# A change to a kernel

A Trainium2 kernel in raw Bass. Each change is traced through the code before it is run; then its result is given, and at the end why.

## The inputs

From the reference program:

~~~python
D_MODEL = 1024
BATCH = 1
SEQ = 512
DEPTH = 2
MEM_LEN = 256
N_EVEN = (DEPTH + 1) // 2
N_ODD = DEPTH // 2
MIX_WIDTH = D_MODEL
EPS = 1e-6
Q_BLOCK = 128
HGRN_DIM = 128
HGRN_WIDTH = MIX_WIDTH // 2
HGRN_HEADS = HGRN_WIDTH // HGRN_DIM
HGRN_CHUNK = 64
DIFF_WIDTH = MIX_WIDTH - HGRN_WIDTH
DIFF_HEADS = 4
DIFF_V_DIM = DIFF_WIDTH // DIFF_HEADS
DIFF_QK_DIM = DIFF_V_DIM // 2
FOX_WIDTH = MIX_WIDTH // 2
FOX_HEADS = 8
FOX_DIM = FOX_WIDTH // FOX_HEADS
CONV_CH = MIX_WIDTH - FOX_WIDTH
CONV_WIDTH = 31
XATTN_HEADS = 4
XATTN_DIM = D_MODEL // XATTN_HEADS
D_FF = 2816
EVEN_IN = 4 * HGRN_WIDTH + 3 * DIFF_WIDTH
EVEN_SPLITS = [HGRN_WIDTH, 2 * HGRN_WIDTH, 3 * HGRN_WIDTH, 4 * HGRN_WIDTH,
               4 * HGRN_WIDTH + DIFF_WIDTH, 4 * HGRN_WIDTH + 2 * DIFF_WIDTH]
ODD_IN = 3 * FOX_WIDTH + FOX_HEADS + 2 * CONV_CH
ODD_SPLITS = [FOX_WIDTH, 2 * FOX_WIDTH, 3 * FOX_WIDTH, 3 * FOX_WIDTH + FOX_HEADS,
              3 * FOX_WIDTH + FOX_HEADS + CONV_CH]
~~~

The reference program's inputs, by name, type and shape:

~~~text
x: float32 [1, 512, 1024]
mem: float32 [1, 256, 1024]
ffn_norm_pre: float32 [2, 2, 1024]
ffn_norm_post: float32 [2, 2, 1024]
ffn_w_gate: float32 [2, 2, 1024, 2816]
ffn_w_up: float32 [2, 2, 1024, 2816]
ffn_w_down: float32 [2, 2, 2816, 1024]
mix_norm_pre: float32 [2, 1024]
mix_norm_post: float32 [2, 1024]
even_w_in: float32 [1, 1024, 3584]
even_w_out: float32 [1, 1024, 1024]
hgrn_lb_logits: float32 [1, 512]
hgrn_norm_g: float32 [1, 512]
diff_lambda: float32 [1, 4, 64]
diff_norm_g: float32 [1, 512]
odd_w_in: float32 [1, 1024, 2568]
odd_w_out: float32 [1, 1024, 1024]
fox_f_bias: float32 [1, 8]
conv_w: float32 [1, 31, 512]
conv_b: float32 [1, 512]
conv_ln_g: float32 [1, 512]
conv_ln_b: float32 [1, 512]
xattn_norm_pre: float32 [2, 1024]
xattn_norm_post: float32 [2, 1024]
mem_norm_g: float32 [2, 1024]
xattn_w_q: float32 [2, 1024, 1024]
xattn_w_kv: float32 [2, 1024, 2048]
xattn_w_o: float32 [2, 1024, 1024]
~~~

## The kernel

This version passes the check below. Parts that the changes do not touch are left out, as marked.

~~~python
import math
from collections import Counter
import numpy as np
import concourse.bass as bass
from concourse import mybir
D = 1024
SEQ = 512
MEM = 256
FF = 2816
DEPTH = 2
assert (DEPTH + 1) // 2 == 1
P = 128
KT = D // P
TT = SEQ // P
MT = MEM // P
EPS = 1e-6
KV_GROUPS = 2 * D // 256
GC = 512
PK = 2
RAW_SLOTS = 4
SPLIT_SLOTS = 4
LOOKAHEAD = 3
HEAD = 128
HALF = SEQ // 2
FOX_HEADS = 8
CONV_W = 31
CONV_T = 4
FF_PASSES = ((0, 6), (6, 5))
NEG = -1e30
FFN_PRE, FFN_POST, MIX_PRE, MIX_POST, X_PRE, X_POST = 0, 32, 64, 80, 96, 112
MEM_G, HGRN_G, DIFF_G, CONV_B, LN_G, LN_B, CONV_TAPS = 128, 144, 148, 152, 156, 160, 164
N_VEC = CONV_TAPS + CONV_W * CONV_T
# ... lines 33 to 47 left out
EVEN_COLS = [("a_f", 512), ("a_q", 0), ("a_g", 1536), ("a_i", 1024), ("b_q", 2048), ("b_k", 2560), ("b_v", 3072)]
# ... lines 49 to 52 left out
def build(nc, A, out):
    f32, f32r, bf16, i8 = mybir.dt.float32, mybir.dt.float32r, mybir.dt.bfloat16, mybir.dt.int8
    ALU, ACT, AX = mybir.AluOpType, mybir.ActivationFunctionType, mybir.AxisListType
    MUL, ADD, SUB = ALU.mult, ALU.add, ALU.subtract
    LAM_INIT = 0.8 - 0.6 * math.exp(-0.3 * 0)
    FLOAT = 4
    top = [(int(nc.sbuf_base) + 511) // 512 * 512]
    def place(name, shape, dt=f32, at=None, size=FLOAT):
        n = (int(np.prod(shape[1:])) * size + 31) // 32 * 32
        if at is None:
            at = top[0]
            top[0] += n
        assert at + n <= nc.sbuf_usable_end, (name, at + n - nc.sbuf_usable_end)
        return nc.alloc_sbuf_tensor_at(name, shape, dt, offset=at)
    NB = 4 * SEQ
# ... lines 68 to 76 left out
    memT = place("memT", [P, KT, MEM])
    ring_at = top[0]
    ring = place("ring", [P, 4, SEQ])
    rsb = place("rsb", [P, SEQ])
    ident = place("ident", [P, P])
    ones = place("ones", [P, P])
    vec = place("vec", [P, N_VEC])
    neg_half = place("neg_half", [P, 16])
    var = place("var", [P, 16])
    rstd = place("rstd", [P, 16])
# ... lines 87 to 90 left out
    lam = place("lam", [P, 8])
    tile_decay = place("tile_decay", [P, 4, TT])
    fbias = place("fbias", [FOX_HEADS, 8])
    head_sel = place("head_sel", [FOX_HEADS, FOX_HEADS, P], f32r)
    ident_bf = place("ident_bf", [P, P], bf16, size=2)
    causal_neg = place("causal_neg", [P, P], bf16, size=2)
# ... lines 97 to 104 stand in the diff
    head_sel_f = place("head_sel_f", [FOX_HEADS, FOX_HEADS, P], f32, at(7 * NB + 128))
    position = place("position", [4, SEQ], f32, at(7 * NB + 1152))
    slope = place("slope", [4, 8], f32, at(7 * NB + 1664))
    x_in = place("x_in", [P, TT, D], f32, y_at)
    square_sum = place("square_sum", [P, SEQ], f32, at(11520))
    out_rows = place("out_rows", [P, TT, D], f32, at(0))
# ... lines 111 to 143 left out
    m_hi = [place(f"m_hi{n}", [P, KT, MEM], f32r, x_at + c * NB * FLOAT) for n, c in enumerate((1, 2))]
    m_lo = place("m_lo", [P, KT, MEM], f32r, x_at + 3 * NB * FLOAT)
    x_k = [place(f"x_k{n}", [P, KT, MEM], f32, at(c)) for n, c in enumerate((2 * NB, UN + 5 * NB + 2560))]
    x_v = [place(f"x_v{n}", [P, MT, D], f32, at(c)) for n, c in enumerate((4 * NB, UN))]
    x_q = [place(f"x_q{n}", [P, KT, SEQ], f32, at(c)) for n, c in enumerate((5 * NB, UN + NB))]
    x_probs = [even_probs, (place("x_probs1", [P, 2, 2, SEQ], f32, at(9216)),
                            place("x_probsT1", [P, 2 * TT, P], f32, at(11264)))]
    PS = nc.alloc_psum_tensor("ps", [P, 8, 512], f32)
    flat = lambda t: t.rearrange("p a b -> p (a b)")
# ... lines 153 to 167 stand in the diff
        "h_squared", "h_added", "h_summed", "ring_squared", "ring_summed"))
    var_ready, rstd_ready, mean_ready, spread_ready, spread_used = map(sem, (
        "var_ready", "rstd_ready", "mean_ready", "spread_ready", "spread_used"))
    gate_scaled, up_scaled, gate_silu, product_ready, mid_hi_ready, mid_lo_ready = map(sem, (
        "gate_scaled", "up_scaled", "gate_silu", "product_ready", "mid_hi_ready", "mid_lo_ready"))
    half_bank_done, y_ready, y_copied, proj_ready, v_ready, y_mixed = map(sem, (
        "half_bank_done", "y_ready", "y_copied", "proj_ready", "v_ready", "y_mixed"))
    scores_ready, negmax_ready, exp_done, probs_ready = map(sem, (
        "scores_ready", "negmax_ready", "exp_done", "probs_ready"))
    probsT_ready, probsT_copied, o_ready, o_copied = map(sem, (
        "probsT_ready", "probsT_copied", "o_ready", "o_copied"))
    head_scaled, kv_copied = sem("head_scaled"), sem("kv_copied")
    softplus_ready, level_diff, level_exp, level_ready, level_scores, level_merged = map(sem, (
        "softplus_ready", "level_diff", "level_exp", "level_ready", "level_scores", "level_merged"))
    decay_ready, cross_ready, cross_scores, cross_copied, cum_ready, cum_hi_ready, cum_lo_ready = map(sem, (
        "decay_ready", "cross_ready", "cross_scores", "cross_copied", "cum_ready", "cum_hi_ready", "cum_lo_ready"))
    sigmoid_ready, conv_ready, conv_added, conv_summed, conv_centred, conv_scaled = map(sem, (
        "sigmoid_ready", "conv_ready", "conv_added", "conv_summed", "conv_centred", "conv_scaled"))
    y_silu = sem("y_silu")
    out_copied, last_out_copied = sem("out_copied"), sem("last_out_copied")
# ... lines 188 to 194 left out
    TOKENS = [slice(0, HALF), slice(HALF, SEQ)]
# ... lines 196 to 220 left out
        free, last = 4 * (group % 2), 4 * ((group + 1) % 2)
        return (free, free + 2, last, free)[t]
    class Engine:
# ... lines 224 to 227 left out
        def run(self, ins, s=None, n=1):
            s = self.chain if s is None else s
            self.made[s.name] += n
            ins.then_inc(s, n)
            self.last = (s, self.made[s.name])
        def own(self):
            self.eng.wait_ge(*self.last)
        def await_(self, s, n=1):
            self.seen[s.name] += n
            self.eng.wait_ge(s, self.seen[s.name])
# ... lines 238 to 241 left out
    def half_bank(bank, half, b):
        return PS[:, bank + 2 * half + b, :].rearrange("p (a n) -> p a n", n=HALF)
    block_ctx = nc.Block()
# ... lines 245 to 273 stand in the diff
            def halves(slot):
                for i in range(2):
                    yield raw[:, slot, i, :], w[(k0 + i) * P:(k0 + i + 1) * P, c0:c0 + GC]
            return halves
        def gate_and_up(l, j, kp, c0):
            def halves(slot):
                for i, name in enumerate(("ffn_w_gate", "ffn_w_up")):
                    w = A[name][l, j].rearrange("(k p) n -> p k n", p=P)
                    yield raw[:, slot, :, i * 256:(i + 1) * 256], w[:, 2 * kp:2 * kp + 2, bass.ds(c0, 256)]
            return halves
        def four_rows(w, k0, c0):
            def halves(slot):
                dst = raw[:, slot].rearrange("p a (b n) -> p (a b) n", n=256)
                src = w.rearrange("(k p) n -> p k n", p=P)
# ... lines 288 to 290 left out
        def forget_rows(w, c0):
            def halves(slot):
                dst = raw[:, slot].rearrange("p a (b n) -> p (a b) n", n=P)
                src = w.rearrange("(k p) n -> p k n", p=P)
                for i in range(2):
                    yield dst[:, 4 * i:4 * i + 4, :], src[:, 4 * i:4 * i + 4, c0:c0 + P]
            return halves
        piece = 0
        for kind, l, arg, ng, np_ in STAGES:
            if kind == "gate_up":
                j, n = arg
                first = straight_groups(ng)
# ... lines 303 to 308 stand in the diff
                        for kp in range(4):
                            load(piece + 4 * (first + q) + kp, 2 * i,
# ... lines 311 to 313 left out
            for g in range(ng):
                for kp in range(group_pieces(kind, g, np_)):
                    if kind == "down":
                        j, n = arg
                        src = two_rows(A["ffn_w_down"][l, j], 2 * FF_PASSES[n][0] + 2 * kp, g * GC)
                    elif kind == "kv":
                        src = four_rows(A["xattn_w_kv"][l], 4 * kp, g * 256)
                    elif kind == "even_in":
                        src = two_rows(A["even_w_in"][l // 2], 2 * kp, EVEN_COLS[g][1])
                    elif kind == "odd_in":
                        name, c0 = ODD_COLS[g]
                        w = A["odd_w_in"][l // 2]
                        src = forget_rows(w, c0) if name == "c_f" else two_rows(w, 2 * kp, c0)
                    else:
                        w = {"mix_out": A["even_w_out" if l % 2 == 0 else "odd_w_out"][l // 2],
                             "xq": A["xattn_w_q"][l], "xo": A["xattn_w_o"][l]}[kind]
                        src = two_rows(w, 2 * kp, g * GC)
# ... lines 331 to 333 left out
        for t in range(TT):
            sp.wait_ge(*((out_copied, t + 1) if t < TT - 1 else (last_out_copied, 1)))
            sp.dma_start(out[0, t * P:(t + 1) * P, :], out_rows[:, t, :]).then_inc(stored, 16)
        sp.wait_ge(stored, 16 * TT)
    @block.gpsimd
    def _(pool):
        E = Engine(pool, pool_step)
# ... lines 341 to 350 left out
        pool.wait_ge(*E.last).then_inc(consts_ready, 1)
        def power(n, c0=0):
            E.await_(var_ready)
            E.run(g.tensor_tensor(rstd[:, c0:c0 + n], var[:, c0:c0 + n], neg_half[:, 0:n], ALU.pow), rstd_ready)
        def make_tables():
# ... lines 356 to 368 left out
            for n, L in enumerate(LEVELS):
# ... lines 370 to 378 left out
                E.own()
                E.run(g.tensor_copy(level_mask[:, n, :], level_f[:]))
                E.own()
            E.run(g.tensor_copy(level_mask[:, len(LEVELS), :], ident[:]), tables_ready)
        def split(base):
            slot = base % RAW_SLOTS
            pool.wait_ge(hi_made, base + 1)
# ... lines 386 to 392 stand in the diff
                if k == 1 or k % 2 == 0:
                    E.await_(h_squared)
                if k > 1:
                    E.own()
                E.run(g.tensor_tensor(y[:, 0, :], y[:, 0, :], y[:, k, :], ADD), h_added)
        def add_result_squares():
            n = E.made[ring_summed.name]
            E.await_(ring_squared)
            for k in range(1, ADDED):
                E.await_(ring_squared)
                first = ring[:, n % 4, :] if k == 1 else square_sum[:]
                if k > 1:
                    E.own()
                E.run(g.tensor_tensor(square_sum[:], first, ring[:, (n + k) % 4, :], ADD), ring_summed,
                      2 if k == 1 else 1)
            E.made[ring_summed.name] += KT - ADDED
            E.seen[ring_squared.name] += KT - ADDED
        products = 0
        for kind, l, arg, ng, np_ in STAGES:
            base_piece = E.piece
            E.piece += sum(group_pieces(kind, g_, np_) for g_ in range(ng))
# ... lines 414 to 419 stand in the diff
                    pool.wait_ge(up_scaled, n)
                    g.tensor_tensor(up[:], gate[:], up[:], MUL).then_inc(product_ready, 1)
# ... lines 422 to 454 left out
    def _(act):
        E = Engine(act, scalar_step)
        a = nc.scalar.activation
        def split(base, g=0):
            slot = base % RAW_SLOTS
            act.wait_ge(raw_full[slot], 32 * (base // RAW_SLOTS + 1) + 32 * g)
            act.wait_ge(pieces_used, base + 1 + 4 * g)
            a(flat(whi[:, slot]), flat(raw[:, slot]), ACT.Copy).then_inc(hi_made, 1)
# ... lines 463 to 466 left out
        def open_pair(half, j, gain):
            for k in (2 * j, 2 * j + 1):
                E.await_(h_ready)
                E.run(a(xhi[:, k, TOKENS[half]], h[:, k, TOKENS[half]], ACT.Copy,
                        scale=vec[:, gain + k:gain + k + 1]), xhi_ready)
        def square_pair(half, j):
            E.run(a(y[:, 2 * j:2 * j + 2, TOKENS[half]], h[:, 2 * j:2 * j + 2, TOKENS[half]], ACT.Square), h_squared)
        def open_second(gain):
            for j in range(KT // 2):
                square_pair(0, j)
            for j in range(KT // 2):
                open_pair(1, j, gain)
                square_pair(1, j)
        def close_squares(kind, bank, half):
            for b in range(2):
                rows = y[:, 4 + 2 * b:6 + 2 * b, TOKENS[half]]
# ... lines 483 to 525 left out
        def memory_input(l):
            for k in range(KT):
                E.run(a(m_hi[l % 2][:, k, :], memT[:, k, :], ACT.Copy,
                        scale=vec[:, MEM_G + l * KT + k:MEM_G + l * KT + k + 1]), m_hi_ready)
        def attention(n_steps, nk_of, n_blocks, o_copy, buffers=fox_probs, meanwhile=None, kv_layer=None):
# ... lines 531 to 533 left out
            for i in range(n_steps + 2):
# ... lines 535 to 545 left out
                if i >= 2:
                    E.await_(o_ready)
                    dst, src = o_copy(i - 2)
# ... lines 549 to 555 left out
                if kv_layer is not None:
# ... lines 557 to 561 left out
                        E.run(a(k, PS[:, 7, :].rearrange("p (a n) -> p a n", n=256), ACT.Copy), kv_copied)
                if meanwhile is not None:
# ... lines 564 to 569 stand in the diff
                E.own()
# ... lines 571 to 584 stand in the diff
            early = from_h(kind, arg)
            if kind == "kv":
                continue
            if kind == "gate_up":
                def body(base, g, n, tile, skip_split=False):
                    for kp in range(4):
                        if not (skip_split and kp == 0):
                            split(base + kp + LOOKAHEAD, g)
# ... lines 593 to 703 left out
            if kind == "odd_in":
# ... lines 705 to 716 left out
                for c in range(CONV_T):
                    E.await_(conv_scaled)
                    E.run(a(y[:, 4 + c, :], conv[:, c, :], ACT.Silu, scale=vec[:, LN_G + c:LN_G + c + 1],
                            bias=vec[:, LN_B + c:LN_B + c + 1]), y_silu)
                    E.own()
                    input_hi(4 + c)
            if kind == "xq":
                attention(8, lambda i: MEM, lambda i: 2 * MT,
                          lambda i: (y[:, 4 * (i // TT):4 * (i // TT) + 4, i % TT * P:(i % TT + 1) * P],
                                     PS[:, 6 + i % 2, :].rearrange("p (a j) -> p a j", j=P)),
                          x_probs[l % 2], lambda i: input_hi(i - TT - 2) if i >= TT + 2 else None)
                E.own()
# ... lines 729 to 735 stand in the diff
        E = Engine(dve, vector_step)
        v = nc.vector
        def split(base, g=0):
            slot = base % RAW_SLOTS
            dve.wait_ge(hi_made, base + 1 + 4 * g)
            v.tensor_tensor(flat(wlo[:, slot]), flat(raw[:, slot]), flat(whi[:, slot]).bitcast(f32),
                            SUB).then_inc(lo_made, 1)
# ... lines 743 to 748 left out
        def input_stats(bank, by_token=False):
# ... lines 750 to 752 left out
            if by_token:
                dve.wait_ge(rstd_ready, E.seen[rstd_ready.name])
# ... lines 755 to 762 left out
        def open_lo(half, j, gain):
            toks = TOKENS[half]
            for k in (2 * j, 2 * j + 1):
                E.await_(xhi_ready)
                E.run(v.scalar_tensor_tensor(out=xlo[:, k, toks], in0=h[:, k, toks],
                                             scalar=vec[:, gain + k:gain + k + 1],
                                             in1=xhi[:, k, toks].bitcast(f32), op0=MUL, op1=SUB), xlo_ready)
# ... lines 770 to 775 left out
        def close_sublayer(kind, l, arg, bank, n, next_gain):
            gain = post_gain(kind, l, arg)
            opens = next_gain is not None
            def evict(half):
                if kind != "down":
                    return
                for b in range(2):
# ... lines 783 to 786 left out
                    rows = y[:, 4 + 2 * b:6 + 2 * b, TOKENS[half]]
# ... lines 788 to 794 left out
            def scale(half, j):
                if j == 0:
                    E.await_(spread_ready)
                rows = y[:, 2 * j:2 * j + 2, TOKENS[half]]
                by = PS[:, bank + 2 * half + 1, 0:HALF].unsqueeze(1).broadcast_to([P, 2, HALF])
                E.run(v.tensor_tensor(rows, rows, by, MUL), spread_used if j == KT // 2 - 1 else None)
                scaled[half, j] = E.last
            def add(half, j):
                dve.wait_ge(*scaled[half, j])
                for k in (2 * j, 2 * j + 1):
                    hk = h[:, k, TOKENS[half]]
                    E.run(v.scalar_tensor_tensor(out=hk, in0=y[:, k, TOKENS[half]],
                                                 scalar=vec[:, gain + k:gain + k + 1], in1=hk, op0=MUL, op1=ADD), h_ready)
# ... lines 808 to 815 left out
            scale(0, 0)
            scale(0, 1)
            add(0, 0)
            split_next()
            add(0, 1)
# ... lines 821 to 835 stand in the diff
            if opens:
                split(E.piece + LOOKAHEAD)
            scale(1, 0)
            scale(1, 1)
            add(1, 0)
            add(1, 1)
            lo(1, 0)
            scale(1, 2)
# ... lines 844 to 849 left out
        def attention(n_steps, nk_of, differential, buffers=fox_probs, meanwhile=None, with_kv=False):
            probs, _ = buffers
            for i in range(n_steps + 1):
                if i < n_steps:
                    E.await_(scores_ready)
                    nk = nk_of(i)
                    E.run(v.tensor_reduce(out=negmax[:, i % 2, :], in_=PS[:, 2 * (i % 2):2 * (i % 2) + 2, 0:nk],
                                          axis=AX.X, op=ALU.max, negate=True), negmax_ready)
                if i >= 1:
# ... lines 859 to 864 left out
                    if differential:
                        E.run(v.tensor_scalar(p1, p1, recip[:, j, 1:2], lam[:, 6:7], MUL, MUL))
                        E.own()
                        E.run(v.scalar_tensor_tensor(out=p0, in0=p0, scalar=recip[:, j, 0:1], in1=p1,
                                                     op0=MUL, op1=ADD), probs_ready)
# ... lines 870 to 872 left out
                if meanwhile is not None:
                    meanwhile(i)
                if differential and i >= 1:
                    split(E.piece + LOOKAHEAD - 1 + i)
# ... lines 877 to 905 stand in the diff
                for w, c in ((w, pair + n) for w in range(CONV_W) for n in range(2)):
                    tap = vec[:, CONV_TAPS + CONV_T * w + c:CONV_TAPS + CONV_T * w + c + 1]
                    if w == 0:
                        E.run(v.tensor_scalar(conv[:, c, :], u[:, c, 0:SEQ], tap,
                                              vec[:, CONV_B + c:CONV_B + c + 1], MUL, ADD))
                    else:
                        dve.wait_ge(*last[c])
                        E.run(v.scalar_tensor_tensor(out=conv[:, c, :], in0=u[:, c, w:w + SEQ], scalar=tap,
                                                     in1=conv[:, c, :], op0=MUL, op1=ADD),
                              conv_ready if w == CONV_W - 1 else None)
                    last[c] = E.last
                    yield
        conv_left = conv_steps()
# ... lines 919 to 931 stand in the diff
            stats = from_h(kind, arg)
            other = 4 * ((E.group + 1) % 2)
            if kind == "gate_up":
                def body(base, g, n, tile, with_stats=False, bank=0):
# ... lines 936 to 945 stand in the diff
                        dve.wait_ge(product_ready, n - 1)
                    v.tensor_tensor(gate[:], PS[:, bank:bank + 2, :],
                                    rsb[:].unsqueeze(1).broadcast_to([P, 2, SEQ]), MUL).then_inc(gate_scaled, 1)
                    if started:
                        dve.wait_ge(mid_lo_ready, n - 1)
                    v.tensor_tensor(up[:], PS[:, bank + 2:bank + 4, :],
                                    rsb[:].unsqueeze(1).broadcast_to([P, 2, SEQ]), MUL).then_inc(up_scaled, 1)
                    dve.wait_ge(up_scaled, n).then_inc(bank_free[bank // 4], 1)
                    dve.wait_ge(mid_hi_ready, n)
                    v.tensor_tensor(mid_lo[:, tile, :], up[:], mid_hi[:, tile, :].bitcast(f32),
                                    SUB).then_inc(mid_lo_ready, 1)
# ... lines 957 to 973 left out
            if kind == "even_in":
                E.await_(tables_ready)
# ... lines 976 to 978 left out
            for g in range(straight(kind, ng)):
# ... lines 980 to 1022 left out
                else:
# ... lines 1024 to 1027 left out
                    scale = {"c_q": 0.125}.get(name, 0.0625 if kind == "xq" else None)
# ... lines 1029 to 1049 left out
            if kind == "even_in":
# ... lines 1051 to 1156 left out
                other = 4 * ((E.group + 1) % 2)
# ... lines 1158 to 1162 left out
            if kind == "odd_in":
# ... lines 1164 to 1170 left out
                other = 4 * ((E.group + 1) % 2)
# ... lines 1172 to 1178 left out
                E.seen[rstd_ready.name] += 1
                E.await_(spread_ready)
                for c in range(CONV_T):
                    E.run(v.tensor_tensor(conv[:, c, :], conv[:, c, :], PS[:, other + 2, :], MUL), conv_scaled)
                for k in range(4, KT):
                    input_lo(k)
            if kind == "xq":
                attention(8, lambda i: MEM, False, x_probs[l % 2],
# ... lines 1187 to 1193 stand in the diff
    def _(pe):
        E = Engine(pe, None)
# ... lines 1196 to 1200 left out
        def kv_piece(l, base, i):
            g, kp = divmod(i, 2)
            weights(base + i)
            if kp == 0:
                if g:
                    E.await_(kv_copied)
                else:
                    E.seen[m_lo_ready.name] += KT
                    pe.wait_ge(m_lo_ready, E.seen[m_lo_ready.name])
# ... lines 1210 to 1222 left out
        def spread(bank, c0=0, fresh=True, src=rstd, ready=rstd_ready):
# ... lines 1224 to 1242 left out
        def wait_evicted(group):
            if group >= 2:
                pe.wait_ge(bank_free[group % 2], group // 2)
# ... lines 1246 to 1248 left out
        def half_piece(slot, kp, out_of, src_hi, src_lo, half, starts, stop, by_bank=False):
# ... lines 1250 to 1260 left out
        def result_sums(kind, bank, half):
            if half == 0:
                E.made[ring_summed.name] += ADDED
                pe.wait_ge(ring_summed, E.made[ring_summed.name])
                E.seen[ring_squared.name] += ADDED
            E.await_(ring_squared, 2)
            if kind != "down":
                E.await_(y_copied, 2)
            n = E.made[ring_summed.name]
            tiles = [square_sum[:, TOKENS[half]]] + [ring[:, (n + b) % 4, TOKENS[i]] for b in range(2) for i in range(2)]
            for j, tile in enumerate(tiles):
                for t in range(2):
                    last = mm(PS[:, bank + 2 * half, t:t + 1], tile[:, t * P:(t + 1) * P], ones[:, 0:1],
                              start=j == 0 and t == 0, stop=j == len(tiles) - 1 and t == 1, skip_group_check=True)
            E.run(last, ring_summed, 2)
        def result_spread(bank, half):
            E.await_(rstd_ready)
# ... lines 1278 to 1303 left out
        def first_group(ended):
            base, bank, other = E.piece, 4 * (E.group % 2), 4 * ((E.group + 1) % 2)
# ... lines 1306 to 1308 left out
            for half in range(2):
                for kp in range(4):
# ... lines 1311 to 1315 left out
                        last.then_inc(pieces_used, 1)
                    if half == 0 and kp == 0 and ended is not None:
# ... lines 1318 to 1323 stand in the diff
                        E.run(column_sums(other, 0, y[:, 0, :], True, True), h_summed)
                    if half and kp == 3:
                        wait_read(E.group + 1)
                        spread(other + 1)
# ... lines 1328 to 1372 left out
        def weights(base, g=0):
            pe.wait_ge(lo_made, base + 1 + RAW_SLOTS + 4 * g)
        def feature_major(slot, kp, n_kp, bank, src_hi, src_lo, k_of, n=SEQ):
# ... lines 1376 to 1391 left out
        def forget_gates(slot, bank):
            w = [t[:, slot].rearrange("p a (b n) -> p (a b) n", n=P) for t in (whi, wlo)]
            for k in range(KT):
                last = three(PS[:, bank, :], w[0][:, k, :], w[1][:, k, :], xhi[:, k, :], xlo[:, k, :],
# ... lines 1396 to 1423 stand in the diff
            if kind == "kv":
                continue
            if stats:
                E.seen[xlo_ready.name] += 2 * KT
            elif kind in ("mix_out", "xo"):
                E.seen[xlo_ready.name] += KT
            x_ready = E.seen[xlo_ready.name] - KT
            if kind == "gate_up":
                def body(base, g, group, n):
                    bank = 4 * (group % 2)
                    for kp in range(4):
                        weights(base + kp, g)
                        if kp == 0:
                            pe.wait_ge(bank_free[group % 2], group // 2 + n)
# ... lines 1438 to 1452 stand in the diff
                E.piece += 4 * (ng - first)
                E.group += ng - first
# ... lines 1455 to 1457 left out
            for g in range(straight(kind, ng)):
                wait_banks(E.group)
                if kind == "mix_out" and g == 1:
                    pe.wait_ge(*((head_scaled, KT) if l % 2 == 0 else (conv_scaled, CONV_T)))
                bank = 4 * (E.group % 2)
                other = 4 * ((E.group + 1) % 2)
# ... lines 1464 to 1468 left out
                if ends_sublayer(kind, arg) and g == 1:
# ... lines 1470 to 1473 left out
                    ended = kind
                    continue
                if kind == "mix_out" and l % 2 == 1 and g == 0:
                    E.await_(conv_added, CONV_T - 1)
# ... lines 1478 to 1622 left out
            if kind == "xq":
# ... lines 1624 to 1633 left out
                def pv(i, o):
                    pair = i // TT
                    for m in range(2):
                        for half in range(2):
                            n = 2 * m + half
                            c = (4 * pair + n) * P
                            for kt in range(MT):
                                last = mm(o[:, n * P:(n + 1) * P], x_v[l % 2][:, kt, c:c + P], x_probs[l % 2][1][:, 2 * m + kt, :],
                                          start=kt == 0, stop=kt == MT - 1)
                    return last
                attention(8, qk, lambda i: [(m, kt) for m in range(2) for kt in range(MT)], pv, x_probs[l % 2])
        last_bank = 4 * ((E.group + 1) % 2)
# ... lines 1646 to 1667 stand in the diff
          "diff_norm_g", "odd_w_in", "odd_w_out", "fox_f_bias", "conv_w", "conv_b", "conv_ln_g", "conv_ln_b",
          "xattn_norm_pre", "xattn_norm_post", "mem_norm_g", "xattn_w_q", "xattn_w_kv", "xattn_w_o"]
# ... lines 1670 to 1682 left out
~~~

## The check

Each version is built for the chip and then run in the instruction-level simulator with its race detector on. The run must end, and the outputs must be finite and agree with the reference within bounds. A version can fail by a data race, a semaphore race, a deadlock, NaN or inf, wrong values, a read of memory that it has not written, or a refusal by the build. The simulator fills memory that was never written with NaN and refuses most reads of bytes that still belong to an earlier tile. The race detector takes semaphore waits and drains, with what follows from them, as order. Queue order serves between TensorE's matmuls and transposes, except in the row-tile case below; on another engine it does not order a compute instruction's write after an earlier compute instruction's read, whatever the distance. It also counts as data races, when nothing orders them, two engines on one PSUM bank and 32-partition quadrant, reads included; two matmuls from different row tiles of one tiling mode into one bank and quadrant; and two Pool instructions in which different Q7 cores both read or both write the same 16 partitions, the cores being counted from each operand's start partition. A wait on an engine's compute instruction covers its earlier compute instructions. Most reads of SBUF or PSUM bytes last written under another tensor's name are refused, padding included.

## Change 1, to the kernel above

~~~diff
--- before.py
+++ after.py
@@ -97,8 +97,8 @@
     level_mask = place("level_mask", [P, len(LEVELS) + 1, P], i8, size=1)
     w_at = top[0]
     at = lambda n: w_at + n * FLOAT
-    mem_in = place("mem_in", [P, MT, D], f32, at(0))
-    mem_sq = place("mem_sq", [P, D], f32, at(2048))
+    mem_in = place("mem_in", [P, MT, D], f32, ring_at)
+    mem_sq = place("mem_sq", [P, D], f32, at(7 * NB))
     rows = place("rows", [P, 3, P], f32, at(3072))
     lam_in = place("lam_in", [P, 4, 64], f32, at(3456))
     level_f = place("level_f", [P, P], f32, at(7 * NB))
@@ -153,15 +153,16 @@
     blocks_of = lambda b0, b1: PS[:, b0:b1, :].rearrange("p a (b j) -> p (a b) j", j=P)
     def sem(name):
         return nc.alloc_semaphore(name)
-    x_loaded, mem_loaded, rows_loaded, small_loaded, stored = map(sem, (
-        "x_loaded", "mem_loaded", "rows_loaded", "small_loaded", "stored"))
+    x_loaded = [sem("first_half_loaded"), sem("second_half_loaded")]
+    mem_loaded, rows_loaded, rest_loaded, small_loaded, stored = map(sem, (
+        "mem_loaded", "rows_loaded", "rest_loaded", "small_loaded", "stored"))
     raw_full = [sem(f"raw_full{i}") for i in range(RAW_SLOTS)]
     hi_made, lo_made, pieces_used = map(sem, ("hi_made", "lo_made", "pieces_used"))
     bank_free = [sem("even_banks_free"), sem("odd_banks_free")]
     vector_step, scalar_step, pool_step = map(sem, ("vector_step", "scalar_step", "pool_step"))
-    consts_ready, tables_ready, vec_ready, mem_squared, mem_scaled, memT_ready, lam_exp = map(sem, (
-        "consts_ready", "tables_ready", "vec_ready", "mem_squared", "mem_scaled", "memT_ready", "lam_exp"))
-    transposed = sem("transposed")
+    consts_ready, tables_ready, vec_ready, rest_ready, mem_squared, mem_scaled, memT_ready, lam_exp = map(sem, (
+        "consts_ready", "tables_ready", "vec_ready", "rest_ready", "mem_squared", "mem_scaled", "memT_ready", "lam_exp"))
+    transposed, out_transposed = sem("transposed"), sem("out_transposed")
     h_ready, xhi_ready, xlo_ready, m_hi_ready, m_lo_ready = map(sem, (
         "h_ready", "xhi_ready", "xlo_ready", "m_hi_ready", "m_lo_ready"))
     h_squared, h_added, h_summed, ring_squared, ring_summed = map(sem, (
@@ -245,29 +246,25 @@
     block = block_ctx.__enter__()
     @block.sync
     def _(sp):
-        sp.dma_start(x_in[:], A["x"][0].rearrange("(t p) d -> p t d", p=P)).then_inc(x_loaded, 16)
-        r = 0
-        for name in ("ffn_norm_pre", "ffn_norm_post", "mix_norm_pre", "mix_norm_post",
-                     "xattn_norm_pre", "xattn_norm_post"):
-            src = A[name]
-            src = src.rearrange("l j (k p) -> (l j k) p", p=P) if len(src.shape) == 3 else \
-                src.rearrange("l (k p) -> (l k) p", p=P)
-            sp.dma_start(rows[r:r + src.shape[0], 0, :], src).then_inc(rows_loaded, 16)
-            r += src.shape[0]
-        r = 0
-        for name in ("mem_norm_g", "hgrn_norm_g", "diff_norm_g", "conv_b", "conv_ln_g", "conv_ln_b"):
-            src = A[name].rearrange("l (k p) -> (l k) p", p=P)
-            sp.dma_start(rows[r:r + src.shape[0], 1, :], src).then_inc(rows_loaded, 16)
-            r += src.shape[0]
-        sp.dma_start(rows[0:CONV_W * CONV_T, 2, :],
-                     A["conv_w"][0].rearrange("w (c p) -> (w c) p", p=P)).then_inc(rows_loaded, 16)
-        sp.dma_start(mem_in[:], A["mem"][0].rearrange("(t p) d -> p t d", p=P)).then_inc(mem_loaded, 16)
-        sp.dma_start(lam_in[:], A["diff_lambda"].broadcast_to([P, 4, 64])).then_inc(small_loaded, 16)
-        with nc.allow_non_contiguous_dma("eight biases, one to a partition"):
-            sp.dma_start(fbias[:, 0:1], A["fox_f_bias"].rearrange("o h -> h o")).then_inc(small_loaded, 16)
+        def load_x(half):
+            sp.dma_start(x_in[:, 2 * half:2 * half + 2, :],
+                         A["x"][0][half * HALF:(half + 1) * HALF].rearrange("(t p) d -> p t d", p=P)).then_inc(x_loaded[half], 16)
+        def load_rest():
+            r = 0
+            for name in ("mem_norm_g", "hgrn_norm_g", "diff_norm_g", "conv_b", "conv_ln_g", "conv_ln_b"):
+                src = A[name].rearrange("l (k p) -> (l k) p", p=P)
+                sp.dma_start(rows[r:r + src.shape[0], 1, :], src).then_inc(rest_loaded, 16)
+                r += src.shape[0]
+            sp.dma_start(rows[0:CONV_W * CONV_T, 2, :],
+                         A["conv_w"][0].rearrange("w (c p) -> (w c) p", p=P)).then_inc(rest_loaded, 16)
+            sp.dma_start(mem_in[:], A["mem"][0].rearrange("(t p) d -> p t d", p=P)).then_inc(mem_loaded, 16)
+            sp.dma_start(lam_in[:], A["diff_lambda"].broadcast_to([P, 4, 64])).then_inc(small_loaded, 16)
+            with nc.allow_non_contiguous_dma("eight biases, one to a partition"):
+                sp.dma_start(fbias[:, 0:1], A["fox_f_bias"].rearrange("o h -> h o")).then_inc(small_loaded, 16)
         def load(base, g, halves):
             slot = base % RAW_SLOTS
-            sp.wait_ge(lo_made, base + 1 + 4 * g)
+            if not isinstance(base, int) or base >= RAW_SLOTS or not isinstance(g, int) or g:
+                sp.wait_ge(lo_made, base + 1 + 4 * g)
             for dst, src in halves(slot):
                 sp.dma_start(dst, src).then_inc(raw_full[slot], 16)
         def two_rows(w, k0, c0):
@@ -303,6 +300,12 @@
                 g0 = FF_PASSES[n][0]
                 for g in range(first):
                     for kp in range(4):
+                        if piece + 4 * g + kp == 0:
+                            load_x(0)
+                        if piece + 4 * g + kp == 1:
+                            load_x(1)
+                        if piece + 4 * g + kp == RAW_SLOTS:
+                            load_rest()
                         load(piece + 4 * g + kp, 0, gate_and_up(l, j, kp, (g0 + g) * 256))
                 with sp.Fori(0, (ng - first) // 2) as i:
                     for q in range(2):
@@ -386,7 +389,6 @@
             pool.wait_ge(lo_made, base + RAW_SLOTS)
             g.tensor_tensor(flat(wlo[:, slot]), flat(raw[:, slot]), flat(whi[:, slot]).bitcast(f32),
                             SUB).then_inc(lo_made, 1)
-        power(MT)
         def add_input_squares():
             E.await_(h_squared, KT // 2)
             for k in range(1, KT):
@@ -414,6 +416,8 @@
             if from_h(kind, arg):
                 add_input_squares()
                 power(TT)
+            if base_piece == 0:
+                power(MT, 8)
             if kind == "gate_up":
                 def multiply(n):
                     pool.wait_ge(gate_silu, n)
@@ -564,6 +568,23 @@
                     meanwhile(i)
             if kv_layer is not None:
                 E.piece += KV_PIECES
+        r = 0
+        for name in ("ffn_norm_pre", "ffn_norm_post", "mix_norm_pre", "mix_norm_post",
+                     "xattn_norm_pre", "xattn_norm_post"):
+            src = A[name]
+            src = src.rearrange("l j (k p) -> (l j k) p", p=P) if len(src.shape) == 3 else \
+                src.rearrange("l (k p) -> (l k) p", p=P)
+            act.dma_start(rows[r:r + src.shape[0], 0, :], src).then_inc(rows_loaded, 16)
+            r += src.shape[0]
+        split(0)
+        E.await_(vec_ready)
+        for j in range(KT // 2):
+            E.seen[h_ready.name] = 2 * j
+            open_pair(0, j, FFN_PRE)
+        for p in range(1, LOOKAHEAD + 1):
+            split(p)
+        act.wait_ge(h_ready, 2 * KT)
+        open_second(FFN_PRE)
         act.wait_ge(mem_loaded, 16)
         for t in range(MT):
             if t:
@@ -571,14 +592,6 @@
             E.run(a(mem_sq[:], mem_in[:, t, :], ACT.Square, accum_out=lam[:, 4 + t:5 + t]), mem_squared)
         E.await_(lam_exp)
         E.run(a(lam[:, 2:4], lam[:, 0:2], ACT.Exp), mem_squared)
-        for p in range(LOOKAHEAD):
-            split(p)
-        E.await_(vec_ready)
-        act.wait_ge(h_ready, 2 * KT)
-        for j in range(KT // 2):
-            open_pair(0, j, FFN_PRE)
-        split(LOOKAHEAD)
-        open_second(FFN_PRE)
         mids = 0
         for n_stage, (kind, l, arg, ng, np_) in enumerate(STAGES):
             base_piece = E.piece
@@ -729,7 +742,7 @@
                 for k in range(4, KT):
                     input_hi(k)
         for t in range(TT - 1):
-            act.wait_ge(transposed, KT + 2 + t + 1)
+            act.wait_ge(out_transposed, t + 1)
             E.run(a(out_rows[:, t, :], flat(PS[:, out_bank(t, E.group):out_bank(t, E.group) + 2, :]), ACT.Copy), out_copied)
     @block.vector
     def _(dve):
@@ -821,15 +834,21 @@
             lo(0, 0)
             split_next()
             lo(0, 1)
+            if not opens:
+                scale(0, 2)
+                scale(0, 3)
+                add(0, 2)
+                add(0, 3)
             evict(1)
             if kind == "down":
                 E.release_banks()
             else:
                 E.seen[half_bank_done.name] += 3
-            scale(0, 2)
-            scale(0, 3)
-            add(0, 2)
-            add(0, 3)
+            if opens:
+                scale(0, 2)
+                scale(0, 3)
+                add(0, 2)
+                add(0, 3)
             half_variance(1)
             lo(0, 2)
             lo(0, 3)
@@ -877,29 +896,42 @@
             if with_kv:
                 E.piece += KV_PIECES
                 dve.wait_ge(lo_made, E.piece + LOOKAHEAD + RAW_SLOTS)
-        dve.wait_ge(small_loaded, 32).then_inc(lo_made, RAW_SLOTS)
-        E.run(v.tensor_tensor(lam_in[:, 0:4:2, :], lam_in[:, 0:4:2, :], lam_in[:, 1:4:2, :], MUL))
-        E.own()
-        E.run(v.tensor_reduce(out=lam[:, 0:2], in_=lam_in[:, 0:4:2, :], axis=AX.X, op=ADD), lam_exp)
-        for k in range(KT):
+        dve.wait_ge(consts_ready, 1).then_inc(lo_made, RAW_SLOTS)
+        def copy_x(half, j):
             E.await_(transposed)
-            E.run(v.tensor_copy(h[:, k, :], PS[:, k, :]), h_ready, 2)
-        E.await_(transposed)
-        E.run(v.tensor_copy(vec[:], PS[:, 0, 0:N_VEC]))
-        E.own()
-        E.run(v.tensor_scalar(vec[:, FFN_POST:FFN_POST + 32], vec[:, FFN_POST:FFN_POST + 32], 0.5, None, MUL))
-        E.run(v.tensor_scalar(vec[:, DIFF_G:DIFF_G + 4], vec[:, DIFF_G:DIFF_G + 4], 1.0 - LAM_INIT, None, MUL),
-              vec_ready)
-        E.await_(mem_squared, 3)
-        E.run(v.tensor_scalar(var[:, 0:MT], lam[:, 4:6], 1.0 / D, EPS, MUL, ADD), var_ready)
-        E.run(v.tensor_tensor(lam[:, 7:8], lam[:, 3:4], lam[:, 2:3], SUB))
-        E.own()
-        E.run(v.tensor_scalar(lam[:, 6:7], lam[:, 7:8], -LAM_INIT, None, ADD))
-        E.await_(rstd_ready)
-        for t in range(MT):
-            E.run(v.tensor_scalar(mem_in[:, t, :], mem_in[:, t, :], rstd[:, t:t + 1], None, MUL), mem_scaled)
-        E.await_(transposed)
-        E.run(v.tensor_copy(memT[:].rearrange("p a b -> p (a b)"), flat(PS[:, 4:8, :])), memT_ready)
+            E.run(v.tensor_copy(h[:, 2 * j:2 * j + 2, TOKENS[half]],
+                                PS[:, 4 + j, :].rearrange("p (a n) -> p a n", n=HALF)), h_ready, 2)
+        def copy_gains():
+            E.await_(transposed)
+            E.run(v.tensor_copy(vec[:, 0:MEM_G], PS[:, 0, 0:MEM_G]))
+            E.own()
+            E.run(v.tensor_scalar(vec[:, FFN_POST:FFN_POST + 32], vec[:, FFN_POST:FFN_POST + 32], 0.5, None, MUL),
+                  vec_ready)
+        def copy_rest(bank):
+            E.await_(transposed)
+            E.run(v.tensor_copy(vec[:, MEM_G:N_VEC], PS[:, bank, 0:N_VEC - MEM_G]), rest_ready)
+            E.own()
+            E.run(v.tensor_scalar(vec[:, DIFF_G:DIFF_G + 4], vec[:, DIFF_G:DIFF_G + 4], 1.0 - LAM_INIT, None, MUL))
+            E.own()
+        def lambda_sums():
+            dve.wait_ge(small_loaded, 32)
+            E.run(v.tensor_tensor(lam_in[:, 0:4:2, :], lam_in[:, 0:4:2, :], lam_in[:, 1:4:2, :], MUL))
+            E.own()
+            E.run(v.tensor_reduce(out=lam[:, 0:2], in_=lam_in[:, 0:4:2, :], axis=AX.X, op=ADD), lam_exp)
+        def memory_variance():
+            E.await_(mem_squared, 3)
+            E.run(v.tensor_scalar(var[:, 8:8 + MT], lam[:, 4:6], 1.0 / D, EPS, MUL, ADD), var_ready)
+            E.run(v.tensor_tensor(lam[:, 7:8], lam[:, 3:4], lam[:, 2:3], SUB))
+            E.own()
+            E.run(v.tensor_scalar(lam[:, 6:7], lam[:, 7:8], -LAM_INIT, None, ADD))
+        def memory_scale():
+            E.seen[rstd_ready.name] += 1
+            dve.wait_ge(rstd_ready, E.seen[rstd_ready.name])
+            for t in range(MT):
+                E.run(v.tensor_scalar(mem_in[:, t, :], mem_in[:, t, :], rstd[:, 8 + t:9 + t], None, MUL), mem_scaled)
+        def memory_copy(bank):
+            E.await_(transposed)
+            E.run(v.tensor_copy(memT[:].rearrange("p a b -> p (a b)"), flat(PS[:, bank:bank + 4, :])), memT_ready)
         def conv_steps():
             last = [None] * CONV_T
             for pair in range(0, CONV_T, 2):
@@ -919,13 +951,24 @@
         def convolve(n):
             for _ in range(n):
                 next(conv_left, None)
-        for p in range(LOOKAHEAD):
-            split(p)
-        for half in range(2):
-            for j in range(KT // 2):
-                open_lo(half, j, FFN_PRE)
-            if half == 0:
-                split(LOOKAHEAD)
+        copy_x(0, 0)
+        copy_x(0, 1)
+        copy_x(0, 2)
+        copy_x(0, 3)
+        copy_gains()
+        split(0)
+        open_lo(0, 0, FFN_PRE)
+        open_lo(0, 1, FFN_PRE)
+        split(1)
+        open_lo(0, 2, FFN_PRE)
+        open_lo(0, 3, FFN_PRE)
+        split(2)
+        for j in range(KT // 2):
+            copy_x(1, j)
+        split(3)
+        for j in range(KT // 2):
+            open_lo(1, j, FFN_PRE)
+        lambda_sums()
         mids = 0
         for n_stage, (kind, l, arg, ng, np_) in enumerate(STAGES):
             base_piece = E.piece
@@ -936,10 +979,18 @@
                     for kp in range(4):
                         if not (with_stats and kp == 0):
                             split(base + kp + LOOKAHEAD, g)
+                        if kp == 1 and base == 0:
+                            copy_rest(other + 2)
                         if kp == 2 and with_stats:
                             input_stats(other)
+                        if kp == 0 and base == 4:
+                            memory_scale()
+                        if kp == 3 and base == 4:
+                            memory_copy(0)
                     if with_stats:
                         input_spread(other)
+                    if base == 0:
+                        memory_variance()
                     dve.wait_ge(pieces_used, base + 4 + SPLIT_SLOTS + 4 * g)
                     started = not isinstance(n, int) or n > 1
                     if started:
@@ -1187,7 +1238,7 @@
                           lambda i: input_lo(i - TT - 3) if i >= TT + 3 else None)
                 for k in range(2, KT):
                     input_lo(k)
-        E.await_(transposed, TT)
+        E.await_(out_transposed, TT)
         E.run(v.tensor_copy(out_rows[:, TT - 1, :], flat(PS[:, out_bank(3, E.group):out_bank(3, E.group) + 2, :])),
               last_out_copied)
     @block.tensor
@@ -1318,6 +1369,10 @@
                         result_sums(ended, other, 1)
                     if half == 0 and kp == 1 and ended is not None:
                         result_spread(other, 1)
+                    if ended is None and (half, kp) == (0, 0):
+                        x_columns(1)
+                    if ended is None and (half, kp) == (1, 1):
+                        rest_columns(other + 2)
                     if half and kp == 2:
                         wait_evicted(E.group + 1)
                         E.await_(h_added, KT - 1)
@@ -1396,28 +1451,33 @@
                              k == 0, k == KT - 1)
             return last
         T = nc.tensor.transpose
-        pe.wait_ge(x_loaded, 16)
         pe.wait_ge(consts_ready, 1).then_inc(pieces_used, SPLIT_SLOTS)
-        for k in range(KT):
-            for t in range(TT):
-                last = T(PS[:, k, t * P:(t + 1) * P], x_in[:, t, k * P:(k + 1) * P], ident[:])
-            E.run(last, transposed)
-        pe.wait_ge(rows_loaded, 16 * 13)
-        pe.wait_ge(h_ready, 1)
         n1 = CONV_TAPS - MEM_G
         n2 = CONV_W * CONV_T
-        T(PS[:, 0, 0:P], rows[:, 0, :], ident[:])
-        T(PS[:, 0, P:P + n1], rows[0:n1, 1, :], ident[0:n1, 0:n1])
-        E.run(T(PS[:, 0, CONV_TAPS:CONV_TAPS + n2], rows[0:n2, 2, :], ident[0:n2, 0:n2]), transposed)
-        pe.wait_ge(h_ready, 2 * KT)
-        E.await_(mem_scaled, MT)
-        memo = PS[:, 4:8, :].rearrange("p a (b j) -> p (a b) j", j=MEM)
-        for k in range(KT):
-            for t in range(MT):
-                last = T(memo[:, k, t * P:(t + 1) * P], mem_in[:, t, k * P:(k + 1) * P], ident[:])
-        E.run(last, transposed)
-        E.await_(memT_ready)
-        E.seen[rstd_ready.name] += 1
+        def x_columns(half):
+            pe.wait_ge(x_loaded[half], 16)
+            if half:
+                pe.wait_ge(h_ready, KT)
+            for j in range(KT // 2):
+                for k in (2 * j, 2 * j + 1):
+                    for t in range(2):
+                        c = k % 2 * HALF + t * P
+                        last = T(PS[:, 4 + j, c:c + P], x_in[:, 2 * half + t, k * P:(k + 1) * P], ident[:])
+                E.run(last, transposed)
+        def rest_columns(bank):
+            pe.wait_ge(rest_loaded, 16 * 7)
+            T(PS[:, bank, 0:n1], rows[0:n1, 1, :], ident[0:n1, 0:n1])
+            E.run(T(PS[:, bank, n1:n1 + n2], rows[0:n2, 2, :], ident[0:n2, 0:n2]), transposed)
+        def memory_columns(bank):
+            E.await_(mem_scaled, MT)
+            memo = PS[:, bank:bank + 4, :].rearrange("p a (b j) -> p (a b) j", j=MEM)
+            for k in range(KT):
+                for t in range(MT):
+                    last = T(memo[:, k, t * P:(t + 1) * P], mem_in[:, t, k * P:(k + 1) * P], ident[:])
+            E.run(last, transposed)
+        x_columns(0)
+        pe.wait_ge(rows_loaded, 16 * 6)
+        E.run(T(PS[:, 0, 0:P], rows[:, 0, :], ident[:]), transposed)
         mids, ended = 0, None
         for kind, l, arg, ng, np_ in STAGES:
             stats = from_h(kind, arg)
@@ -1438,15 +1498,23 @@
                         pe.wait_ge(xlo_ready, x_ready + 2 * kp + 2)
                         slot = (base + kp) % SPLIT_SLOTS
                         feature_major(slot, kp, 4, bank, xhi, xlo, lambda a_, b_: 2 * a_ + b_).then_inc(pieces_used, 1)
+                        if base == 4 and kp == 2:
+                            wait_evicted(2)
+                            memory_columns(0)
                 first = straight_groups(ng)
                 for q in range(first):
                     wait_banks(E.group)
+                    if E.group == 1:
+                        E.await_(rest_ready)
                     if stats and q == 0:
                         first_group(ended)
                     else:
                         body(E.piece, 0, E.group, 0)
                         E.piece += 4
                         E.group += 1
+                if E.group == 2:
+                    E.seen[rstd_ready.name] += 1
+                    E.await_(memT_ready)
                 with pe.Fori(0, (ng - first) // 2) as i:
                     for q in range(2):
                         body(E.piece + 4 * q, 2 * i, E.group + q, i)
@@ -1646,22 +1714,22 @@
         h0 = 2 * KT * 4 * DEPTH
         def to_rows(t, k):
             return T(PS[:, out_bank(t, E.group) + k // 4, k % 4 * P:(k % 4 + 1) * P], h[:, k, t * P:(t + 1) * P], ident[:])
-        result_sums(ended, last_bank, 1)
         wait_evicted(E.group)
         pe.wait_ge(h_ready, h0 + KT)
         for t in range(2):
             for k in range(KT):
                 last = to_rows(t, k)
-            E.run(last, transposed)
+            E.run(last, out_transposed)
+        result_sums(ended, last_bank, 1)
         result_spread(last_bank, 1)
         pe.wait_ge(out_copied, 1)
         for k in range(KT):
             pe.wait_ge(h_ready, h0 + KT + k + 1)
             last = to_rows(2, k)
             if k == KT - 1:
-                E.run(last, transposed)
+                E.run(last, out_transposed)
             last = to_rows(3, k)
-        E.run(last, transposed)
+        E.run(last, out_transposed)
     block_ctx.__exit__(None, None, None)
 INPUTS = ["x", "mem", "ffn_norm_pre", "ffn_norm_post", "ffn_w_gate", "ffn_w_up", "ffn_w_down",
           "mix_norm_pre", "mix_norm_post", "even_w_in", "even_w_out", "hgrn_norm_g", "diff_lambda",
~~~

### Trace

1. Hunks in order.
 - `mem_in` moves to `ring_at`, `mem_sq` to `at(7 * NB)`.
 - `x_loaded` becomes two semaphores; `rest_loaded`, `rest_ready` and `out_transposed` are added.
 - SP loads x in halves, puts the other small loads in `load_rest`, and drops the `lo_made` wait for pieces 0 to 3.
 - Pool's `power(MT)` becomes `power(MT, 8)` after `power(TT)`.
 - ACT issues the six gain DMAs, opens half 0, splits 1 to 3, opens half 1, then squares memory. Its last copies wait `out_transposed`.
 - `close_sublayer` moves `scale/add(0, 2..3)` ahead of `evict(1)` when nothing opens.
 - Vector and PE spread the prologue over groups 0 and 1 (banks 0, 4 to 7, 6, 0 to 3).
 - The PE tail moves `result_sums` after two row transposes.

2. Placement. `mem_in` is 2·1024 = 2048 floats and `ring` is 4·512 = 2048, an exact fit. Ring is written by the result squares of a later stage, which need PE work issued after the memory transposes. `mem_sq` covers 7NB to 7NB+1024, over `level_f` (128 floats) and part of `head_sel_f` (7NB+128 to 7NB+1152). Could Pool's tables collide with ACT's squares? The call of `make_tables` is left out. The stage loop shows `power(MT, 8)` before the gate_up branch. That power waits `var_ready` 2, which Vector gives after `mem_squared` 3, so a table built inside that branch follows both ACT writes. A build before `consts_ready` precedes them. The calling line itself cannot be seen.

3. `transposed`, by count. PE: `x_columns(0)` gives 1 to 4, gains 5, `x_columns(1)` 6 to 9, rest 10, memory 11. Vector takes 1 to 4 in `copy_x(0, j)`, 5 in `copy_gains`, 6 to 9 in `copy_x(1, j)`, 10 in `copy_rest`, 11 in `memory_copy`. The orders match. Each `copy_x` adds 2 to `h_ready`: 8 after half 0, 16 after both, equal to `2 * KT`.

4. Start-up cycle? PE's piece 0, half 0 needs `lo_made` 5 and `xlo_ready` 2. Vector gives 4 on `consts_ready`, then `split(0)`, then `open_lo(0, 0)`. ACT's `split(0)` needs `raw_full[0]` 32 and `pieces_used` 1; PE posts 4. `open_pair` waits `h_ready` 1 to 8, all met by half 0. Vector's splits 1 and 2 need ACT splits which wait only on loads. `copy_x(1, 0)` waits for `x_columns(1)`, which PE issues after (half, kp) = (0, 0). Piece 3 at half 0 gets `split(3)` after that copy. It closes.

5. PSUM of these transposes. `x_columns(1)` overwrites banks 4 to 7 after `h_ready` 8, so all first-half reads have ended. Gains in bank 0 are read by `copy_gains` before `open_lo(0, 0)`, whose `xlo_ready` gates the first matmul there. `rest_columns` writes bank 6 at (1, 1); (1, 0) waited for half-1 xlo, behind every `copy_x(1, j)`. Group 1 enters banks 4 to 7 only after `E.await_(rest_ready)`. The Trainium skill counts a PE write against a VectorE read in one bank and quadrant as a collision. The column sums at (1, 2) go to bank 4 and the spread to bank 5, while `copy_rest` reads bank 6.

6. x_in lies at `y_at`. ACT squares into y only after `act.wait_ge(h_ready, 2 * KT)`. That follows every x transpose, so no x row is lost.

7. Small rows. ACT loads 32+32+16+16+16+16 = 128 rows with six increments of 16, and PE waits 96. The rest are 16+4·5 = 36 = n1 and 124 = n2, seven DMAs, 112. `copy_rest` takes 160 columns into 128 to 288, and N_VEC is 288. ACT reads only columns below 128 meanwhile. The rows share space with the middle tile, whose exact offset is left out. The gate writes follow `pieces_used` 8, after `rest_columns` in PE's order, and the middle tile is written after them.

8. Loading the rest. `load_rest` is issued before `load(4)`, without a wait of its own. `lambda_sums` needs `small_loaded` 32; ACT needs `mem_loaded` 16, then `lam_exp`. ACT reaches `split(4)` afterwards, and Vector's `split(4)` and `copy_rest` follow. Nothing there waits on a later group. This needs `straight_groups(6)` to be 2; its body is left out, but the new `E.group == 2` and `base == 4` agree with 2.

9. Memory statistics. `var_ready` 1 comes from `input_stats`, 2 from `memory_variance` after `mem_squared` 3. Pool takes TT first, then columns 8 to 9 of the 16-wide `var` and `rstd`. PE's first spread waits `rstd_ready` 1, and it adds one at group 2, giving 2. Vector's `memory_scale` adds one; the omitted input functions must have added the first, as the old balance needed.

10. Memory transposes in group 1. Vector at base 4, kp 0: `split(7)`, then `memory_scale`. ACT's `split(10)` needs `pieces_used` 11, met when piece 6 ends. PE increments for piece 6, then waits `bank_free[0]` 1 (group 0 evicted, earlier on Vector) and `mem_scaled` 2. Vector's `split(10)` therefore proceeds and `memory_copy(0)` takes 11. Piece 7 already has `split(7)`. Could group 2 overwrite banks 0 to 3 under the copy? `bank_free` does not cover it, but `E.await_(memT_ready)` stands before the `Fori`. Closed.

11. Vector's in-place write to `mem_in` follows ACT's reads through `mem_squared`. The two ACT writes to `mem_sq` have `E.own()` between. The vec gains use `E.own()` between the copy and the 0.5 scale.

12. The tail. `h0` = 2·8·4·2 = 128; PE waits 136. The new order gives `add(0, 0..3)` before `evict(1)` and before `half_variance(1)`, which would need the postponed `result_sums`. No cycle. Does `scale(0, 2)` lose the wait that covered the first eviction? Its rows y[4:6] of half 0 were squared before the sums that led to `spread_ready`, which `scale(0, 0)` awaited, so the write is covered. `wait_evicted(E.group)` concerns the free banks, released by the group before last. ACT waits `out_transposed` 1, 2, 3; PE gives 4; Vector waits 4. Half-0 transposes read tokens 0 to 255 while half-1 adds write 256 to 511.

13. Weighing. No printed line shows a fault. The riskiest new access is the PE write of memory into banks 0 to 3 between groups 0 and 2, closed by `wait_evicted(2)` before it and `E.await_(memT_ready)` after it. What remains is the unseen call of `make_tables` against `mem_sq`, and the unseen `rstd_ready` bookkeeping. The forecast is a pass.

Verdict before the run: it passes the check (chance of passing: 81 in 100).

### Result

The version passed the check. It also gave the right result on a Trainium2 chip.

## Why change 1 passed

A near version failed with a semaphore race:

~~~text
SemaphoreRace: PE (I-8013) waits for semaphore $100 x_loaded >= 16, which can be met by SP (I-134) (incremented it to 16) and also by SP (I-137) (incremented it to 32): on hardware the wait may pass after either.
~~~

From that version to this one:

~~~diff
--- before.py
+++ after.py
@@ -154,6 +154,7 @@
     def sem(name):
         return nc.alloc_semaphore(name)
-    x_loaded, mem_loaded, rows_loaded, rest_loaded, small_loaded, stored = map(sem, (
-        "x_loaded", "mem_loaded", "rows_loaded", "rest_loaded", "small_loaded", "stored"))
+    x_loaded = [sem("first_half_loaded"), sem("second_half_loaded")]
+    mem_loaded, rows_loaded, rest_loaded, small_loaded, stored = map(sem, (
+        "mem_loaded", "rows_loaded", "rest_loaded", "small_loaded", "stored"))
     raw_full = [sem(f"raw_full{i}") for i in range(RAW_SLOTS)]
     hi_made, lo_made, pieces_used = map(sem, ("hi_made", "lo_made", "pieces_used"))
@@ -248,5 +249,5 @@
         def load_x(half):
             sp.dma_start(x_in[:, 2 * half:2 * half + 2, :],
-                         A["x"][0][half * HALF:(half + 1) * HALF].rearrange("(t p) d -> p t d", p=P)).then_inc(x_loaded, 16)
+                         A["x"][0][half * HALF:(half + 1) * HALF].rearrange("(t p) d -> p t d", p=P)).then_inc(x_loaded[half], 16)
         def load_rest():
             r = 0
@@ -1455,5 +1456,5 @@
         n2 = CONV_W * CONV_T
         def x_columns(half):
-            pe.wait_ge(x_loaded, 16 * (half + 1))
+            pe.wait_ge(x_loaded[half], 16)
             if half:
                 pe.wait_ge(h_ready, KT)
~~~

The place where this change could most easily have broken is the split of the x load. SP issues `load_x(0)` before piece 0's weights and `load_x(1)` before piece 1's. `load` no longer waits for the first four pieces, so nothing on SP holds the second x load until the first has landed.

The version that passed gives each half its own semaphore: `x_loaded = [sem("first_half_loaded"), sem("second_half_loaded")]`. `load_x` increments `x_loaded[half]` and PE waits `pe.wait_ge(x_loaded[half], 16)`. One DMA adds 16 to each semaphore, so 16 can only mean that half has landed.

The near version shared one `x_loaded` and waited `16 * (half + 1)`. Its message says the wait for 16 can be met by I-134, which brought it to 16, and also by I-137, which brought it to 32. In the code only `load_x` increments `x_loaded`, so these are the two x loads.

The deciding rule is in the message and in the Trainium skill's DMA page: two DMAs in flight on one semaphore can fill the count with the later one's engine increments before the earlier has landed. The small-load semaphores that several DMAs share are safe by the code: PE waits for the whole total, 96 on `rows_loaded` and 112 on `rest_loaded`, and Vector for 32 on `small_loaded`.

The trace in hindsight. The forecast was right, but no step decided the real risk. Step 1 notes that `x_loaded` "becomes two semaphores" and no later step asks what one shared semaphore would have allowed. Steps 7 and 8 count 96, 112 and 32 correctly without stating that only the full total is safe.

Step 4 is false in "wait only on loads": ACT's splits 1 and 2 also wait `pieces_used` 2 and 3, met by the 4 posted by PE, and stand behind `open_pair`, which needs `h_ready` up to 8.

The result settles, for the check, the doubts on the left-out `make_tables` call in step 2, `straight_groups` in step 8 and the `rstd_ready` count in step 9. Step 5's half-1 wait and step 12's bank release also rested on left-out lines.

To carry over. When one load is split into two DMAs that may be in flight together, check whether any wait asks for less than the total on a semaphore they share; such a wait is not safe, and a semaphore per DMA mends it, as does waiting for the whole total.
